# A change to a kernel

A Trainium2 kernel in raw Bass. Each change is traced through the code before it is run; then its result is given, and at the end why.

## The inputs

From the reference program:

~~~python
D_MODEL = 1024
BATCH = 1
SEQ = 256
DEPTH = 1
CTX_LEN = 256
GRID_W = 64
EPS = 1e-6
ATT_HEADS = 8
ATT_KV_HEADS = 2
ATT_GROUP = ATT_HEADS // ATT_KV_HEADS
HEAD_DIM = 128
ROPE_PAIRS_PER_AXIS = HEAD_DIM // 4
ROPE_THETA = 10000.0
Q_BLOCK = 128
GLA_HEADS = 4
GLA_DK = 64
GLA_DV = 128
GLA_RANK = 16
GLA_TAU = 16.0
GLA_CHUNK = 64
HY_WIDTH = 512
HY_ORDER = 2
HY_BANDS = 16
HY_EMB = 1 + 2 * HY_BANDS
HY_FFN = 64
HY_DECAY_SLOW = -math.log(1e-2) / 1.5
HY_DECAY_FAST = -math.log(1e-2) / 0.3
N_EXPERTS = 16
N_GROUPS = 4
EXPERTS_PER_GROUP = N_EXPERTS // N_GROUPS
TOP_K = 2
D_EXPERT = 512
N_BRANCH = 3
ATT_Q_W = ATT_HEADS * HEAD_DIM
ATT_KV_W = ATT_KV_HEADS * HEAD_DIM
GLA_K_W = GLA_HEADS * GLA_DK
GLA_V_W = GLA_HEADS * GLA_DV
KV_SPLITS = (ATT_KV_W, ATT_KV_W, GLA_K_W, GLA_V_W, 2 * GLA_RANK)
REST_SPLITS = (ATT_Q_W, GLA_K_W, GLA_V_W, 3 * HY_WIDTH, N_BRANCH * D_MODEL)
N_KV_COLS = sum(KV_SPLITS)
N_IN = N_KV_COLS + sum(REST_SPLITS)
DEPTH_2 = 2
PLE_DIM = 256
def setup_inputs(seed=0):
    out = dict(first_inputs(seed))
    for name, value in second_inputs(seed + 1).items():
        if name != "x":
            out[name + "_2"] = value
    return out
def setup_inputs(seed=0):
    import zlib
    import numpy as np
    out = dict(_drawn_inputs(seed))
    spreads = {}
    factors = {'q_norm_g': 8.0,
     'k_norm_g': 8.0,
     'gla_ba': 8.0,
     'gla_norm_g': 5.134,
     'hy_conv_b': 4.454,
     'hy_pos_b1': 8.0,
     'hy_sin_freq': 8.0,
     'hy_pos_b2': 5.719,
     'hy_decay': 2.85,
     'ab_q_norm_2': 8.0,
     'ab_kv_norm_2': 8.0,
     'c_subln_2': 8.0,
     'ffn_conv_b_2': 8.0}
    for name, (base, spread) in spreads.items():
        noise = np.random.default_rng([zlib.crc32(name.encode()), seed]).standard_normal(out[name].shape)
        drawn = base * np.exp(spread * noise) if base else spread * noise
        out[name] = jnp.asarray(drawn.astype(out[name].dtype))
    for name, factor in factors.items():
        out[name] = (out[name] * factor).astype(out[name].dtype)
    return out
~~~

## The kernel

This version passes the check below. Parts that the changes do not touch are left out, as marked.

~~~python
from collections import namedtuple
from contextlib import ExitStack
import math
import numpy as np
import concourse.bass as bass
from concourse import mybir
F32 = mybir.dt.float32
I32 = mybir.dt.int32
F32R = mybir.dt.float32r
ALU = mybir.AluOpType
ACT = mybir.ActivationFunctionType
AX = mybir.AxisListType
# ... lines 13 to 20 left out
RAW = 5
RAW_FIRST = 3
WS = 3
AHEAD = 2
# ... lines 25 to 32 left out
Q = (4, 5, 6, 7)
S = (2, 3)
# ... lines 35 to 44 left out
def shape_constants():
# ... lines 46 to 64 left out
    out |= {"Rax": rax, "Ra": ra, "Rb": rb}
# ... lines 66 to 81 left out
    small = ["ident", "ones", "freq", "negt", "row0", "rank", "fold", "eps", "Tf", "Tb", "SGf", "SGb", "SFf", "SFb",
             "Rax", "Ra", "Rb", "cosx", "sinx"]
    at, n = {}, 0
    for k in small:
        at[k] = (n, out[k].shape[1])
# ... lines 87 to 120 left out
for _s, _names in {"sums": ("ps", "tr", "rw", "gr"), "filter_pe": ("ang", "f", "hsm", "hf"),
                   "gla_pe": ("la", "cum", "ke", "kk", "ss", "gs", "go"), "gate_pe": ("rt", "gt", "gb", "tt", "cnt", "gx", "sg", "ptp", "scat", "crw", "rsb"),
                   "down": ("dn", "fd0", "fd1"), "filter_dve": ("anga", "angc", "F", "PM", "hsum", "HF"),
                   "gla_dve": ("GA1", "LAm", "LA", "KE", "KI", "SS", "AT", "YGLA"), "norm_dve": ("ABs", "sqs", "z", "var", "xn", "x1", "wor", "dnr", "pgm", "XRv", "RSS", "RWs", "CRW", "rrd", "xs2"),
                   "gate_dve": ("scr", "GH", "cntv", "idx", "P", "G4", "gates", "GD", "SGT", "GT", "XGl"),
                   "norm_act": ("ssq", "std", "mo", "G", "pga", "XRa", "RSB"), "gate_act": ("S3", "XGh", "PTs", "GB", "fg"), "expert_pe": ("hs", "ht", "ds", "ys"),
                   "filter_act": ("dec", "AB", "hid", "HFa"),
                   "gla_act": ("GKT", "GA", "GV", "LAe", "LAl", "GKK", "GQ", "EN", "KEe", "OG")}.items():
    SHARED.update({_n: _s for _n in _names})
class Book:
    def __init__(self, sem):
# ... lines 132 to 138 stand in the diff
        if not self.final and label not in self.value:
            return self.of(label[0]), 0, 0
        return self.of(label[0]), self.value[label], self.level[label]
    def bank(self, *label):
        return self.banks.get(label, 0)
    def load(self, name, n=1):
        return self.sem("ld_" + name), 16 * n
    def place(self, i):
        if len(self.places) <= i or self.placed_of != len(self.stream):
            wide = next((j for j, p in enumerate(self.stream) if p.place is not None), len(self.stream))
            order = list(range(RAW_FIRST, RAW)) + [(wide + j) % RAW_FIRST for j in range(RAW_FIRST)]
            self.places, count, last = [], [0] * RAW, [None] * RAW
            for j in range(max(i + 1, len(self.stream))):
                s = j % RAW_FIRST if j < wide else order[(j - wide) % RAW]
                count[s] += 1
                self.places.append((s, count[s], last[s]))
                last[s] = j
            self.placed_of = len(self.stream)
        return self.places[i]
# ... lines 158 to 163 stand in the diff
        return self.cuts().index(i) % WS if i < len(self.stream) else 0
    def before(self, i):
        n = self.cuts().index(i)
        return self.cuts()[n - WS] if n >= WS else None
class Program:
    def __init__(self, book, eng):
        self.book, self.eng, self.seen = book, eng, {}
        self.pieces, self.ahead = lambda: 0, lambda level: None
    def up(self, *label, by=1):
        b, s = self.book, SHARED.get(label[0], label[0])
        b.count[s] = b.count.get(s, 0) + by
        b.value[label], b.level[label] = b.count[s], self.pieces()
        return b.of(label[0]), by
    def wait_ge(self, sem, value, level=0):
        self.ahead(level)
        if value > self.seen.get(id(sem), 0):
            self.seen[id(sem)] = value
            self.eng.wait_ge(sem, value)
# ... lines 182 to 186 left out
class Memory:
# ... lines 188 to 203 left out
        at = nc.sbuf_base
        self.arena = sb("arena", ARENA)
        self.pairs = nc.alloc_sbuf_tensor_at("pairs", [128, ARENA], F32R, offset=at)
        self.bank = [ctx.enter_context(nc.psum_tensor(f"bank{i}", [128, 512], F32)) for i in range(8)]
        self.stat_at = {}
        self.lay_out()
    def f(self, o, n, split=None):
        assert o + n <= ARENA
        ap = self.arena[:, o:o + n]
        return ap if split is None else ap.rearrange("p (a b) -> p a b", a=split)
# ... lines 214 to 220 left out
    def cols(self, name, n):
        if name not in self.stat_at:
            o = sum(k for _, k in self.stat_at.values())
# ... lines 224 to 227 left out
    def C(self, name):
        o, n = CAT[name]
        return self.cst[:, o:o + n]
    def vcol(self, name, i=0, n=1):
        return self.vec[:, VOFF[name] + i:VOFF[name] + i + n]
    def lay_out(self):
# ... lines 234 to 311 left out
        self.P = self.pairs[:, 20424:21192].rearrange("p (i n) -> p i n", i=2)
# ... lines 313 to 319 left out
        self.AM, self.RRl = f(ARENA - 1280, 512), f(ARENA - 768, 512)
# ... lines 321 to 324 left out
        self.CSK = f(6144, 512, 2)
# ... lines 326 to 329 left out
        self.QT, self.KT, self.VV = f(b, 2048, 8), f(b + 2048, 2048, 8), f(b + 4096, 2048, 2)
        t1 = [f(512 * i, 512) for i in range(4)]
        e = [f(b + 6144 + 512 * i, 512) for i in range(8)]
        self.PT = [e[4], e[5]]
# ... lines 334 to 336 left out
        self.CQ, self.CSQ, self.CK = f(0, 768, 3), f(768, 768, 3), f(1536, 512, 2)
        self.CR, self.CRR = e[3][:, 0:256], e[3][:, 256:512]
        parts = lambda o, k: self.pairs[:, o:o + 256 * k].rearrange("p (k t) -> p k t", k=k)
        self.CQS = Op(parts(b + 3072, 3), parts(b + 1024, 3), None)
        self.CKS = Op(parts(b + 4608, 2), parts(b + 5632, 2), None)
        self.RNl = self.RNb + e[0:2]
# ... lines 343 to 353 stand in the diff
    return Op(X.hi[:, :, i * 128:i * 128 + 128], X.lo[:, :, i * 128:i * 128 + 128], X.ready)
def tensor_program(K, M, pe):
    P = Program(K, pe)
    at, up, C, D, bank = K.at, P.up, M.C, M.D, M.bank
    turn, held, taken, late, ahead = {}, {}, [0], [], [AHEAD]
    P.pieces = lambda: taken[0] + ahead[0]
    def mm(o, l, r, start, stop):
        return pe.matmul(o, l, r, start=start, stop=stop, skip_group_check=True)
    def mm3(o, l, r, start, stop):
        mm(o, l[0], r[0], start, False)
        mm(o, l[0], r[1], False, False)
        return mm(o, l[1], r[0], False, stop)
    def chain(o, sides):
        for i, (l, r) in enumerate(sides):
            last = mm(o, l, r, i == 0, i == len(sides) - 1)
# ... lines 369 to 371 left out
    def claim(label, free, among=Q):
        turn[among] = turn.get(among, 0) + 1
        b = among[turn[among] % len(among)]
        if b in held:
            P.wait_ge(*at(*held[b]))
        held[b], K.banks[label] = free, b
        return bank[b]
    def take(src, k0, nk, c0, n, raw=False, place=None):
        i = taken[0]
        taken[0] += 1
# ... lines 382 to 391 left out
        K.used[h.n] = label or ("used", h.n)
        inst.then_inc(*up(*K.used[h.n]))
    def group(name, m0, src, c0, nt, Xs, nk, free, width=128, banks=Q, hook=None, each=None):
        units = [(j, X) for j in range(nt) for X in Xs]
        n = nt * width
        per = min(PIECE // n, nk)
        outs = []
        for k0 in range(0, nk, per):
            kk = min(per, nk - k0)
            h = take(src, k0, kk, c0, n)
            for i in range((len(units) + 1) // 2):
                m = m0 + 2 * i // len(Xs)
                if k0 == 0:
                    outs.append(claim(("pj", name, m), free(m), banks))
                for u, (j, X) in enumerate(units[2 * i:2 * i + 2]):
                    c = slice(j * width, j * width + width)
                    for k in range(kk):
                        P.wait_ge(*at(*X.ready(k0 + k)))
                        last = mm3(outs[i][0:width, u * 256:u * 256 + 256], (h.hi[:, k, c], h.lo[:, k, c]),
                                   (X.hi[:, k0 + k, :], X.lo[:, k0 + k, :]), k0 + k == 0 and u == 0, k0 + k == nk - 1)
                if k0 + kk == nk and 2 * i + 2 < len(units):
                    last.then_inc(*up("pj", name, m))
                if each and 2 * i + 2 < len(units):
                    each()
            if k0 + kk == nk:
                leave(h, last, "pj", name, m)
            else:
                leave(h, last)
            if hook:
                hook()
            if each:
                each()
    def project(name, src, c0, tiles, Xs, nk, free, width=128, banks=Q, hook=None):
        per = 4 // len(Xs) if width == 128 else tiles
        for t0 in range(0, tiles, per):
            group(name, t0, src, c0 + t0 * width, min(per, tiles - t0), Xs, nk, free, width, banks, hook)
    def token_major(name, src, c0, n, blocks, nk, free, banks=Q, hook=None):
        per = 512 // n
        kp = min(PIECE // n, nk)
        outs = [claim(("pj", name, i), free(i), banks) for i in range(0, len(blocks), per)]
        for k0 in range(0, nk, kp):
            h = take(src, k0, kp, c0, n)
            for i, X in enumerate(blocks):
                for k in range(kp):
                    P.wait_ge(*at(*X.ready(k0 + k)))
                    last = mm3(outs[i // per][:, (i % per) * n:(i % per) * n + n],
                               (X.hi[:, k0 + k, :], X.lo[:, k0 + k, :]), (h.hi[:, k, :], h.lo[:, k, :]),
                               k0 + k == 0 and i % per == 0, k0 + k == nk - 1)
                if k0 + kp == nk and i % per == per - 1 and i + 1 < len(blocks):
                    last.then_inc(*up("pj", name, i + 1 - per))
                if hook and i + 1 < len(blocks):
                    hook()
            if k0 + kp == nk:
                leave(h, last, "pj", name, len(blocks) - per)
            else:
                leave(h, last)
            if hook:
                hook()
    def mod_columns():
        while late:
            c = late.pop(0)
# ... lines 453 to 456 left out
            for m in range(4):
                o = 512 * (c % 2) + 128 * m
                last = mm(bank[0][:, 2 * (4 * c + m):2 * (4 * c + m) + 2], M.mrow[0:4, o:o + 128], C("fold")[0:4, :],
                          True, True)
            last.then_inc(*up("modcol", c))
    def mod_chunk(c):
        for k0 in (0, 4):
# ... lines 464 to 467 left out
            for k in range(4):
                for i, x in enumerate((h.hi, h.lo)):
                    last = mm(o[:, :], M.sct[:, 4 * (k0 + k):4 * (k0 + k) + 128], x[:, k, :],
# ... lines 471 to 479 left out
    def mod_whole(c, k0, n, b):
        for k in range(k0, k0 + n):
# ... lines 482 to 486 left out
            last = mm(bank[b][:, :], M.sct[:, 4 * k:4 * k + 128].bitcast(F32), whole[0].hi[:, k % 4, :], k == 0, k == 7)
# ... lines 488 to 491 left out
    def turn_block(key, src, among=Q, parts=1, name=None):
        outs = [claim(("tr", key, j), ("lo", name, j) if name else ("mo", key, j), among) for j in range(4)]
# ... lines 494 to 502 left out
    def rows(key, w, X, nk, r0, tile, ready, first, last_, free, among, order, place=None, label=None, hook=None):
        def tiles(h, k0, i, q):
            if first and k0 == 0:
                claim(("rw", key, i, q), free(i, q), (among[2 * i + q],))
            for k in range(2):
# ... lines 508 to 510 left out
                last = mm3(bank[among[2 * i + q]][:, :], (X.hi[:, x, t], X.lo[:, x, t]), (h.hi[:, k, c], h.lo[:, k, c]),
                           first and k0 + k == 0, last_ and k0 + k == nk - 1)
            return last
        tail = max(0, nk - 4) if last_ else nk
        for k0 in range(0, tail, 2):
            h = take(w, r0 + k0, 2, 0, 1024, place=place)
            for i, q in order:
                last = tiles(h, k0, i, q)
            leave(h, last, *(label if k0 + 2 == nk else ()))
        if last_:
            pieces = [(take(w, r0 + k0, 2, 0, 1024, place=place), k0) for k0 in range(tail, nk, 2)]
            ahead[0] = 1
            for i, q in order:
                if hook and (i, q) == order[3]:
                    hook()
                for h, k0 in pieces:
                    last = tiles(h, k0, i, q)
                    if (i, q) == order[3] and k0 + 2 < nk:
                        leave(h, last)
                if (i, q) == order[3]:
# ... lines 531 to 533 left out
            ahead[0] = AHEAD
    def spread_row(c, among):
        o = claim(("gr", c), ("G", c), among)
# ... lines 537 to 539 left out
        mm(o[:, :], C("fold")[0:5, 0:1].broadcast_to([5, 128]), M.mrow[0:5, x:x + 512], True, True).then_inc(*up("gr", c))
    def norm_sums(key, rq, m, among=S):
        o = claim(("nss", key), ("nn", key), among)
        P.wait_ge(*at("nsq", key))
        for i in range(m):
            last = mm(o[:, i:i + 1], rq[:, 128 * i:128 * i + 128], C("ones")[:, 0:1], True, True)
        last.then_inc(*up("nss", key))
    def norm_spread(key, rr, n):
        P.wait_ge(*at("nro", key))
        P.wait_ge(*at("nrr", key))
        mm(bank[K.bank("nss", key)][:, 0:n], C("ones"), rr, True, True).then_inc(*up("nbc", key))
    def rotate(key, ready, R, src, parts, among=S):
        o = claim(("rot", key), ("rs", key), among)
        P.wait_ge(*at(*ready))
        n = src.shape[1]
        mm(o[0:parts, 0:n], R, src, True, True).then_inc(*up("rot", key))
    ahead[0] = 0
# ... lines 557 to 559 left out
    mm(o[0:64, 0:256], M.w1[0:33, :], M.pemb[0:33, :], True, True).then_inc(*up("ang", 0))
# ... lines 561 to 563 left out
    mm(o[0:64, 0:256], M.w2[0:64, :], M.hid[0:64, :], True, True).then_inc(*up("ang", 1))
    mod_whole(0, 0, 4, 1)
    for o_ in range(2):
        for i in range(2):
# ... lines 568 to 570 left out
            for q in (2 * o_, 2 * o_ + 1):
# ... lines 572 to 574 left out
                mm(o[:, :], M.hid[0:64, i * 128:i * 128 + 128], M.w3[0:64, q * 512:q * 512 + 512], True,
# ... lines 576 to 595 left out
    ahead[0] = AHEAD
# ... lines 597 to 599 left out
    W = D["w_in"]
    HL, HR = M.HL, M.HR
    def input_columns(c, *hooks):
        hooks = list(hooks)
        group(("u", c), 0, W, 3104 + 512 * c, 4, (HL,), 8, lambda m: ("uv", 4 * c + m + 1),
              hook=lambda: hooks.pop(0)())
# ... lines 606 to 625 left out
    def queries(m0, *hooks):
        hooks = list(hooks)
        group("aq", m0, W, 1312 + m0 * 128, 4, (HL,), 8, lambda m: ("rn", "aq", m), hook=lambda: hooks.pop(0)())
    def query_sums(m0, among):
        keys = [("aq", m0 + 2 * i) for i in range(2)]
        o = claim(("nss", keys[0]), ("nn", keys[1]), among)
        K.banks[("nss", keys[1])] = K.banks[("nss", keys[0])]
        for i, key in enumerate(keys):
            P.wait_ge(*at("nsq", key))
            for j in range(4):
                last = mm(o[:, 4 * i + j:4 * i + j + 1], M.RQq[i][:, 128 * j:128 * j + 128], C("ones")[:, 0:1], True, True)
            last.then_inc(*up("nss", key))
    def query_spread(m):
        before = ("aq", m - 2)
# ... lines 640 to 644 left out
    def query_turn(m, among):
        rotate(("aq", m), ("nn", ("aq", m)), C("Rax"), M.QR[:, m:m + 2, :].rearrange("p a t -> p (a t)"), 128, among)
# ... lines 647 to 664 left out
    project("ak", W, 0, 2, (HL, HR), 8, lambda m: ("rn", "ak", m))
# ... lines 666 to 668 left out
    steps = [lambda: [norm_sums(("ak", h), M.RQa[h], 4, (4 + h,)) for h in range(2)], lambda: query_turn(2, (2,)),
             lambda: [norm_spread(("ak", h), M.RRa[h], 512) for h in range(2)],
             lambda: [rotate(("ak", h), ("nn", ("ak", h)), C("Rax"), M.RNa[h][:, 0:256], 128) for h in range(2)]]
    token_major("av", W, 256, 256, tokens, 8, lambda i: ("VVa", i), (6, 7), lambda: steps.pop(0)())
    query_sums(4, (1,))
    def scores(u):
        h, i = u // 2, u % 2
        o = claim(("s", "a", u), ("ex", "a", u), (4 + u % 2,))
        P.wait_ge(*at("roped", ("ak", h // 4)))
# ... lines 678 to 685 stand in the diff
        last.then_inc(*up("pt", name, u))
    def weighed(u):
        h = u // 2
        o = claim(("y", "a", u), ("YA", "a", u), (2 + u % 2,))
        P.wait_ge(*at("VVa", 2))
        P.wait_ge(*at("PT", "a", u))
# ... lines 692 to 694 left out
    for i in range(16 + 3):
        if i < 16:
            scores(i)
        if 2 <= i < 16 + 2:
            flip("a", i - 2, M.Ea[(i - 2) % 3], (0, 1, 2, 3))
# ... lines 700 to 705 left out
    project("gk", W, 512, 2, (HL, HR), 8, lambda m: ("GKT", m))
    project("ga", W, 1184, 1, (HL, HR), 8, lambda m: ("GA", m))
    token_major("gv", W, 768, 512, tokens, 8, lambda i: ("GV", i))
    for i in range(4):
# ... lines 710 to 713 left out
        mm(o[:, :], M.GA[64:128, i * 128:i * 128 + 128], M.W2[64:128, :], True, True).then_inc(*up("la", i))
# ... lines 715 to 722 left out
    project("gq", W, 2336, 2, (HL,), 8, lambda m: ("GQ",))
    for d, name in enumerate(("Tf", "Tb")):
        o = claim(("cum", d), ("EN", d))
        P.wait_ge(*at("LA", 3))
        for j in range(2):
            for i in range(2):
                x, f = j * 256 + i * 128, d * 256 + j * 128
                last = mm(o[:, x:x + 128], M.LA[:, i, f:f + 128], C(name), True, True)
# ... lines 731 to 742 left out
    def states():
# ... lines 744 to 752 left out
        for n in range(3):
            for d in range(2):
# ... lines 755 to 757 left out
                for j in range(2):
                    last = mm(o[:, j * 256:j * 256 + 256], M.KE[r, c // 2, d, j * 128:j * 128 + 128],
# ... lines 760 to 762 left out
    group("og", 0, W, 2592, 4, (HL,), 8, lambda m: ("OG", m), banks=(2, 3), each=lambda: steps.pop(0)())
    def in_chunks(h):
# ... lines 765 to 768 left out
        for d in range(2):
            for i in range(2):
                x, t = (d * 2 + i) * 128, slice(i * 128, i * 128 + 128)
                last = mm(o[:, x:x + 128], M.EN[p, d, j, t], M.EP[p, d, j, t], True, True)
        last.then_inc(*up("gs", h))
    def gla_out(h):
# ... lines 775 to 777 left out
        if hh == 0:
            claim(("go", j), ("rn", "g", j), (2 + j,))
# ... lines 780 to 782 left out
        for i in range(2):
            for d in range(2):
                mm(o[:, x0 + i * 128:x0 + i * 128 + 128], M.GV[:, i, h * 128:h * 128 + 128], am[:, d, i, :],
# ... lines 786 to 788 left out
        for d in range(2):
            for c in range(4):
                last = mm(o[:, x0 + c * 64:x0 + c * 64 + 64], M.SS[p, d, j, c, :], M.EP[p, d, j, c * 64:c * 64 + 64],
# ... lines 792 to 805 left out
    def branch_gates(t0, steps):
        group("bg", t0, W, 4640 + 128 * t0, 4, (HL,), 8, lambda m: ("BG", m), banks=(6, 7) if t0 < 8 else Q,
              hook=lambda: steps.pop(0)())
    def long_branch(t0, step):
        group("hy", t0, D["w_br_hy"], 128 * t0, 4, (M.YH,), 4, lambda m: ("mt", 0, m), banks=(6, 7), hook=step)
# ... lines 811 to 816 left out
    def router_shift():
# ... lines 818 to 820 left out
        mm(o[:, 0:16], C("ones"), M.RSS, True, True).then_inc(*up("crw"))
# ... lines 822 to 841 left out
    H2S, H2T, A4, EX = M.H2S, M.H2T, (0, 1, 2, 3), ("moe_w_gate", "moe_w_up", "moe_w_down")
    def route(b, j):
# ... lines 844 to 848 left out
        for k in range(4 * j, 4 * j + 4):
            last = mm(o[:, 0:16], M.XR[:, k, b * 128:b * 128 + 128], M.RWs[:, k, :], k == 0, k == 7)
        if j:
            last.then_inc(*up("rt", b))
    def counts():
# ... lines 854 to 856 left out
        mm(o[:, 0:8], C("ones"), hot, True, True)
        mm(o[:, 8:16], C("SFb"), hot, True, True).then_inc(*up("cnt"))
# ... lines 859 to 866 left out
    def way_back():
        o = claim(("rsb",), ("RSB",), (2, 3))
        P.wait_ge(*at("rrd"))
        mm(o[:, 0:256], C("ones"), M.RRd, True, True).then_inc(*up("rsb"))
# ... lines 871 to 886 left out
    def spread():
# ... lines 888 to 893 left out
        for e0 in (0, 2):
            o = claim(("gb", e0), ("GB", e0), (0, 1))
            P.wait_ge(*at("GT"))
            for j in range(2):
                last = mm(o[:, j * 256:j * 256 + 256], C("ident")[0:4, e0 + j:e0 + j + 1].broadcast_to([4, 128]),
# ... lines 899 to 926 left out
        X = M.HDS[u % 2]
# ... lines 928 to 941 left out
    def scatter():
        for i in range(2):
            for q in range(2):
                o = claim(("rw", "dn", i, q), ("dnr", i, q), (2 * i + q,))
                P.wait_ge(*at("PTs", 1))
                for s in range(3):
                    P.wait_ge(*at("lo", "Y", (s, q)))
                    for x in (M.Y[s].hi, M.Y[s].lo):
                        last = mm(o[:, :], M.BACK[:, s, i * 128:i * 128 + 128], x[:, q, :], s == 0 and x is M.Y[s].hi, False)
# ... lines 951 to 973 left out
    def down(e):
        rows("dn", D[EX[2]][e::4], M.HD[e % 2], 4, 0, lambda k: k, lambda k: ("lo", f"HD{e}", k // 2),
                   False, e == 3, None, A4, HALVES, 3, ("dn", e))
    ahead[0] = 0
# ... lines 978 to 989 left out
    ahead[0] = AHEAD
# ... lines 991 to 1003 left out
    for e in range(1, 5):
        if e < 4:
            hidden(e)
        if e == 1:
            for c in (10, 11):
                spread_row(c, (2, 3))
# ... lines 1010 to 1018 stand in the diff
            last = mm(o[:, i * 256:i * 256 + 256], q[:, i * 128:i * 128 + 128], k, True, True)
        last.then_inc(*up(("s", "t")[b < 4], name, u))
    def weighed_half(name, u, col, among):
        o = claim(("y", name, u), ("YA", name, u), among)
        p = slice(64 * (u % 2), 64 * (u % 2) + 64)
        P.wait_ge(*at("PT", name, u))
        chain(o[p, 0:256], [(M.VV[:, j, col:col + 64], M.PT[u % 2][:, j * 256:j * 256 + 256])
# ... lines 1026 to 1029 left out
    def turn_tokens(key, name):
        ahead[0] = 1
        for b in range(2):
            for j in range(2):
                o = claim(("tr", key, b, j), ("lo", name, b, j), A4)
# ... lines 1035 to 1039 left out
        ahead[0] = AHEAD
    def ffn(i, X):
# ... lines 1042 to 1065 left out
        def down_rows(c, m0, nk):
            rows(("fd", i), wd, M.HFF, nk, m0, lambda k: (m0 + k) % 11, lambda k: ("lo", f"HFF{i}", m0 + k),
                 c == 0, c == 4, lambda b, q: ("z", ("ln", i, 1), b, q), A4, BLOCKS, None, (f"fd{i}", c))
# ... lines 1069 to 1077 left out
    def after_mixer(i, X):
# ... lines 1079 to 1083 left out
        rows(("pg", i), D["ple_w_gate"][i], X, 8, 0, lambda k: k, lambda k: ("lo", f"XSf{i}", 1, k // 4), True, True,
             lambda b, q: ("pga", i, b, q), A4, HALVES)
    mixed = [Op(M.XS.hi, M.XS.lo, lambda k: ("lo", "XSm0", k if k >= 4 else k // 2)), named(M.XS, "XSm1")]
    W = D["ab_w_in"]
    X = named(M.XS, "XS0")
    group("bq", 0, W, 0, 4, (X,), 8, lambda m: ("rn", "bq", m))
    group("bk", 0, W, 512, 4, (X,), 8, lambda m: ("rn", "bk", m),
          hook=(lambda hooks: lambda: hooks.pop(0)())([lambda: turn_group("bq", 0, C("Ra"), M.RNb), lambda: None]))
    token_major("bv", W, 1024, 512, [tokens_of(X, i) for i in range(2)], 8, lambda i: ("VV", "b", i))
    turn_group("bk", 0, C("Ra"), M.RNb)
    units = iter(range(8 + 3))
    def local_step():
        i = next(units)
        if i < 8:
# ... lines 1098 to 1100 left out
            pair_scores("b", i, M.QT[p, i // 2, :], M.KT[p, i // 2, :], 4 + i % 2, ("ms", i))
        if 2 <= i < 8 + 2:
            flip("b", i - 2, M.Eb[(i - 2) % 3], (0, 2, 1, 3))
        if i >= 3:
            P.wait_ge(*at("VV", "b", 1))
            weighed_half("b", i - 3, 64 * (i - 3), ((i - 3) % 2,))
    def latent_sums():
        o = claim(("nss", "latent"), ("nn", "latent"), (2,))
        P.wait_ge(*at("sqs"))
        for c, X2 in enumerate((M.CSQ, M.CSK)):
# ... lines 1111 to 1122 stand in the diff
    local_step()
    latent_sums()
    local_step()
    norm_spread("latent", M.RRl, 512)
    local_step()
    P.wait_ge(*at("CRz"))
    rotate(("kr", 0), ("CR",), C("Rb")[0:96, 0:96], M.CR[0:96, :], 96, (3,))
    local_step()
    ahead[0] = AHEAD
    local_step()
    def lq_turn(m0):
        for m in (m0, m0 + 2):
            rotate(("lq", m), ("rn", "lq", m), C("Rb")[0:96, 0:96], M.RNl[m // 2][0:96, :], 96, A4)
    CQS, CKS = named(M.CQS, "CQS"), named(M.CKS, "CKS")
    group("lq", 0, D["ab_w_q_up"], 0, 8, (CQS,), 3, lambda m: ("rn", "lq", m), width=96)
    h = take(D["ab_w_kv_up"], 0, 2, 0, 1024)
    for h0 in range(0, 8, 2):
        o = claim(("kn", h0), ("KTl", h0), A4)
# ... lines 1141 to 1150 left out
    for i in range(2):
        o = claim(("vl", i), ("VV", "l", i), Q)
# ... lines 1153 to 1159 left out
    for i in range(8 + 3):
        if i < 8:
# ... lines 1162 to 1164 left out
            pair_scores("l", i, M.QT[0:96, i, :], M.KT[0:96, i, :], 4 + i % 2, ("ex", "l", i))
        if 2 <= i < 8 + 2:
            flip("l", i - 2, M.Eb[(i - 2) % 3], (0, 2, 1, 3))
        if i >= 3:
            P.wait_ge(*at("VV", "l", 1))
# ... lines 1170 to 1172 left out
    W = D["c_w_qkv"]
    X = named(M.XC2, "XC2")
    order = [("cq", 0, 0), ("cq", 4, 512), ("ck", 0, 1024), ("ck", 4, 1536)]
    for n, (name, m0, c0) in enumerate(order):
        hooks = [lambda: None, lambda: None]
        if n:
            before, b0, _ = order[n - 1]
# ... lines 1180 to 1212 stand in the diff
    at, up, C, D, w = K.at, P.up, M.C, M.D, P.wait_ge
    n_cut = [0]
    def cut_until(level):
        while n_cut[0] < min(level, len(K.stream)):
            i = n_cut[0]
            n_cut[0] += 1
            p = K.stream[i]
            if not p.raw:
                n, both = p.nk * p.n, M.cut[K.slot(i)]
                w(*at("hi_w", i)[:2])
                v.tensor_tensor(both[:, PIECE:PIECE + n], M.raw[K.place(i)[0]][:, 0:n], both[:, 0:n].bitcast(F32),
                                ALU.subtract).then_inc(*up("lo_w", i))
    P.ahead, P.pieces = cut_until, lambda: n_cut[0]
# ... lines 1226 to 1240 left out
    def condition():
# ... lines 1242 to 1244 left out
        v.tensor_copy(M.sct[:, 32:156], M.sc[:, 0, 0:1].broadcast_to([128, 124])).then_inc(*up("v2"))
# ... lines 1246 to 1300 left out
    cut_until(3)
# ... lines 1302 to 1311 left out
    cut_until(5)
    filter_out(1)
    magnitudes()
    cut_until(8)
# ... lines 1316 to 1336 left out
    def input_columns(c):
        for m0 in (0, 2):
            src = M.bank[K.bank("pj", ("u", c), m0)]
            w(*at("uva", 4 * c + m0 + 1))
            for j in range(2):
                m = 4 * c + m0 + j
                conv(m, src[:, j * 256:j * 256 + 256], M.UV[:, m, :], "hy_conv_w", m, 24 + m, "uv", m)
    def products(o):
        for j in range(2):
            R, I = M.XF[:, j, :], M.XF[:, 2 + j, :]
# ... lines 1347 to 1353 left out
            v.tensor_tensor(M.YF[:, j, :], R, a, ALU.mult).then_inc(*up("v"))
# ... lines 1355 to 1357 left out
            v.tensor_tensor(M.YF[:, 2 + j, :], R, bb, ALU.mult).then_inc(*up("v"))
# ... lines 1359 to 1662 left out
    def places():
# ... lines 1664 to 1719 left out
    first = next((j for j, p in enumerate(K.stream) if p.place is not None), 0)
# ... lines 1721 to 1723 left out
    places()
# ... lines 1725 to 1733 left out
    cut_until(first + 1)
# ... lines 1735 to 1738 left out
    cut_until(first + 2)
# ... lines 1740 to 1826 left out
    cut_until(n_cut[0] + 1)
# ... lines 1828 to 1845 left out
    def turned(name, n_groups, dst, cos, sin, RN, RC, lo=0, hi=128, first=0):
        for m0 in range(first, n_groups, 4):
            for m in (m0, m0 + 2):
                x = RN[m // 2 % len(RN)]
                w(*at("rn", name, m))
                turn_cos(x[lo:hi, :] if hi < 128 else x, dst[lo:hi, m:m + 2, :] if hi < 128 else dst[:, m:m + 2, :],
                         cos[lo:hi, :], 2)
            for m in (m0, m0 + 2):
# ... lines 1854 to 1856 left out
    turned("bq", 4, M.QT, M.cosA, M.sinA, M.RNb, M.RCb)
    turned("bk", 4, M.KT, M.cosA, M.sinA, M.RNb, M.RCb)
    def masked(u):
        E = M.Eb[u % 3]
        w(*K.load("am"))
        w(*at("s", "b", u))
        if u >= 3:
            w(*at("pt", "b", u - 3))
        v.scalar_tensor_tensor(out=E, in0=M.bank[K.bank("s", "b", u)][:, :], scalar=0.125, in1=M.AM,
                               op0=ALU.mult, op1=ALU.add).then_inc(*up("ms", u))
        w(*at("ms", u))
        exponents("b", u, E, 2, 1.0)
    def counted(u):
        E = M.Eb[u % 3]
        w(*at("ex", "b", u))
# ... lines 1872 to 1889 stand in the diff
    w(*at("nbc", "latent"))
    for key, x, nk, gname, c0 in (("lq", M.CQ, 3, "ab_q_norm_2", 0), ("lk", M.CK, 2, "ab_kv_norm_2", 256)):
        for k in range(nk):
            v.scalar_tensor_tensor(out=x[:, k, :], in0=x[:, k, :], scalar=M.vcol(gname, k), in1=sums[:, c0:c0 + 256],
                                   op0=ALU.mult, op1=ALU.mult).then_inc(*(up("nn", "latent") if c0 and k == nk - 1 else
                                                                          up("pn", key, k)))
    w(*at("CR"))
    w(*at("rots", 1))
    v.tensor_tensor(M.CRR[64:96, :].unsqueeze(1), M.CR[64:96, :].unsqueeze(1), wide(M.cosB[64:96, :], 1),
# ... lines 1899 to 1903 left out
    turn_sin(("kr", 0), M.CRR[64:96, :].unsqueeze(1), M.sinB[64:96, :], M.RCb[0], 1, 64, 96)
# ... lines 1905 to 1907 left out
    turned("lq", 4, M.QT, M.cosB, M.sinB, M.RNl, M.RCb, 0, 96)
    w(*at("pj", "lq", 6))
    w(*at("roped", ("kr", 0)))
    v.tensor_copy(M.KT[64:96, :, :], wide(M.CRR[64:96, :], 8)).then_inc(*up("KTr"))
    turned("lq", 8, M.QT, M.cosB, M.sinB, M.RNl, M.RCb, 0, 96, 4)
    for i in range(8 + 1):
# ... lines 1914 to 1916 left out
        if i >= 1:
            w(*at("ex", "l", i - 1))
# ... lines 1919 to 2016 left out
    turned("cq", 8, M.QT, M.cosA, M.sinA, M.RNc, M.RCc)
    turned("ck", 8, M.KT, M.cosA, M.sinA, M.RNc, M.RCc)
    def differ(u):
        E, E2 = M.Ec[u % 3], M.E2c[u % 3]
        l, l2 = M.cols(("c", u, "l"), 2), M.cols(("e", u, "l"), 2)
        w(*at("ex", "c", u))
        w(*at("ex", "e", u))
        v.reciprocal(l2, l2).then_inc(*up("v"))
        v.reciprocal(l, l).then_inc(*up("v2"))
# ... lines 2026 to 2031 left out
        w(*at("v2"))
        w(*at("v"))
        for i in range(2):
            x = slice(i * 256, i * 256 + 256)
            v.scalar_tensor_tensor(out=E[:, x], in0=E[:, x], scalar=l[:, i:i + 1], in1=E2[:, x], op0=ALU.mult,
                                   op1=ALU.add).then_inc(*(up("en", "c", u) if i else up("v")))
    for i in range(8 + 5):
        if i < 8:
            w(*at("s", "c", i))
            exponents("c", i, M.bank[K.bank("s", "c", i)][:, :], 2, 0.125)
            w(*at("t", "c", i))
# ... lines 2043 to 2048 stand in the diff
            j = (i - 6) // 2
            x = M.MX[:, 2 * j:2 * j + 2, :]
            normed(("c", j), x.rearrange("p a t -> p (a t)"), SLN)
            cut_lo("XSm1", j, M.XS.lo[:, 2 * j:2 * j + 2, :], x, M.XS.hi[:, 2 * j:2 * j + 2, :])
    after_mixer(1)
def scalar_program(K, M, a):
    P = Program(K, a)
    at, up, C, D, w = K.at, P.up, M.C, M.D, P.wait_ge
    n_cut = [0]
    def cut_until(level):
        while n_cut[0] < min(level, len(K.stream)):
            i = n_cut[0]
            n_cut[0] += 1
            p = K.stream[i]
            if not p.raw:
                n = p.nk * p.n
                w(*K.landed(i))
                if K.before(i) is not None:
                    w(*at(*K.used.get(K.before(i), ("used", -1)))[:2])
                a.activation(M.cut[K.slot(i)][:, 0:n], M.raw[K.place(i)[0]][:, 0:n], ACT.Copy).then_inc(*up("hi_w", i))
    P.ahead, P.pieces = cut_until, lambda: n_cut[0]
# ... lines 2070 to 2104 left out
    cut_until(3)
# ... lines 2106 to 2128 left out
    cut_until(5)
    filter_out(1)
    cut_until(6)
    mod_row(1)
    cut_until(7)
    mod_row(2, 0)
    cut_until(8)
# ... lines 2136 to 2150 left out
    def input_columns(c):
        for m0 in (0, 2):
            w(*at("pj", ("u", c), m0))
            for j in range(2):
                m = 4 * c + m0 + j
                a.activation(M.UV[:, m, :], M.bank[K.bank("pj", ("u", c), m0)][:, j * 256:j * 256 + 256], ACT.Identity,
# ... lines 2157 to 2182 left out
    def norm_copy(name, m, x, rq, *free):
        key = (name, m)
        a.activation(x, M.bank[free[0]][:, 0:512], ACT.Copy).then_inc(*up("rn", name, m))
        w(*at("rn", name, m))
# ... lines 2187 to 2194 left out
    def queries(m0):
        for i in range(2):
            m = m0 + 2 * i
            w(*at("pj", "aq", m))
            norm_copy("aq", m, M.QR[:, m:m + 2, :].rearrange("p a t -> p (a t)"), M.RQq[i], K.bank("pj", "aq", m))
    def query_roots_of(m0):
        w(*at("nss", ("aq", m0 + 2)))
        for i in range(2):
            norm_root(("aq", m0 + 2 * i), query_roots[i], EPS, 4 * i)
# ... lines 2204 to 2209 left out
    for h in range(2):
        w(*at("pj", "ak", h))
        norm_copy("ak", h, M.RNa[h], M.RQa[h], K.bank("pj", "ak", h))
# ... lines 2213 to 2215 left out
    for i in (0, 2):
        w(*at("pj", "av", i))
        a.activation(M.VVa[:, i:i + 2, :], M.bank[K.bank("pj", "av", i)][:, :].rearrange("p (i n) -> p i n", i=2),
                     ACT.Copy).then_inc(*up("VVa", i))
    query_roots_of(4)
    def weights(name, u, src, E, g, scale, full=True):
# ... lines 2222 to 2224 left out
        for i in range(g):
            x = slice(i * n, i * n + n)
            label = up("ex", name, u) if i == g - 1 else up("a")
            if full:
                a.activation(E[:, x], src[:, x], ACT.Exp, bias=nm[:, i:i + 1], scale=scale,
                             accum_out=l[:, i:i + 1]).then_inc(*label)
            else:
                a.activation(E[:, x], src[:, x], ACT.Exp, bias=nm[:, i:i + 1], scale=scale).then_inc(*label)
    def flipped(name, u, PT):
        w(*at("pt", name, u))
        if u >= 2:
            w(*at("y", name, u - 2))
        a.activation(PT[u % 2], M.bank[K.bank("pt", name, u)][:, :], ACT.Copy).then_inc(*up("PT", name, u))
    for i in range(16 + 3):
        if i < 16:
            if i >= 3:
                w(*at("pt", "a", i - 3))
# ... lines 2242 to 2249 left out
    for m in range(2):
        w(*at("pj", "gk", m))
        a.activation(M.GKT[:, m, :], M.bank[K.bank("pj", "gk", m)][:, :], ACT.Copy).then_inc(*up("GKT", m))
    w(*at("pj", "ga", 0))
    a.activation(M.GA[96:128, :], M.bank[K.bank("pj", "ga", 0)][96:128, :], ACT.Copy).then_inc(*up("GA", 0))
    for i in range(4):
        w(*at("pj", "gv", i))
        a.activation(M.GV[:, i, :], M.bank[K.bank("pj", "gv", i)][:, :], ACT.Copy).then_inc(*up("GV", i))
# ... lines 2258 to 2262 left out
        a.activation(lw, lw, ACT.Exp, scale=-1.0).then_inc(*up("a"))
    w(*at("a"))
    for i in range(4):
        a.activation(M.LW[i], M.LW[i], ACT.Ln, bias=1.0).then_inc(*up("LAl", i))
# ... lines 2267 to 2271 left out
    a.activation(M.GQ, M.bank[K.bank("pj", "gq", 0)][:, :].rearrange("p (j t) -> p j t", j=2), ACT.Copy).then_inc(*up("GQ"))
# ... lines 2273 to 2292 left out
    def branch_gate(m, dst):
        w(*at("pj", "bg", m))
        a.activation(dst, M.bank[K.bank("pj", "bg", m)][:, :].rearrange("p (j t) -> p j t", j=2),
# ... lines 2296 to 2310 left out
    for j in range(4):
        if j == 2:
            w(*at("pj", "gl", 6))
# ... lines 2314 to 2342 left out
    first = next((j for j, p in enumerate(K.stream) if p.place is not None), 0)
    for k in range(8):
        if k in (3, 6):
            cut_until(first + k // 3)
# ... lines 2347 to 2435 left out
    def copied(name, m, dst, before=None, rows=128):
        w(*at("pj", name, m))
        if before:
            w(*at("roped", before))
        a.activation(dst[0:rows, :], M.bank[K.bank("pj", name, m)][0:rows, :], ACT.Copy).then_inc(*up("rn", name, m))
    def values(name, tag, dst):
        for i in range(2):
            w(*at("pj", name, i))
            a.activation(dst(i), M.bank[K.bank("pj", name, i)][:, :], ACT.Copy).then_inc(*up("VV", tag, i))
# ... lines 2445 to 2448 left out
    values("bv", "b", lambda i: M.VV[:, i, 0:512])
# ... lines 2450 to 2454 left out
    def latent(m0):
        w(*at("pj", "lc", m0))
        for j in range(min(2, 5 - m0)):
            a.activation(CQK[m0 + j], M.bank[K.bank("pj", "lc", m0)][:, j * 256:j * 256 + 256],
                         ACT.Copy).then_inc(*(up("LC", m0) if j or m0 == 4 else up("a")))
# ... lines 2460 to 2466 left out
    for i in range(8 + 3):
# ... lines 2468 to 2471 left out
        if 2 <= i < 8 + 2:
            flipped("b", i - 2, M.PT)
        if i >= 3:
            half_out("b", i - 3, (i - 3) // 2)
        if 3 <= i < 6:
            latent(2 * i - 6)
        if i == 5:
# ... lines 2479 to 2484 stand in the diff
        if i == 9:
            for name, x, nk, dst, key in (("CQS", M.CQ, 3, M.CQS, ("pn", "lq", 2)), ("CKS", M.CK, 2, M.CKS, ("nn", "latent"))):
                w(*at(*key))
                for j in range((nk + 1) // 2):
# ... lines 2489 to 2495 left out
    for h0 in range(0, 8, 2):
        w(*at("kn", h0))
        a.activation(M.KT[0:64, h0:h0 + 2, :], M.bank[K.bank("kn", h0)][0:64, :].rearrange("p (j t) -> p j t", j=2),
                     ACT.Copy).then_inc(*up("KTl", h0))
    for i in range(2):
        w(*at("vl", i))
        a.activation(M.VV[:, i, 0:512], M.bank[K.bank("vl", i)][:, :], ACT.Copy).then_inc(*up("VV", "l", i))
    for i in range(8 + 3):
        if i < 8:
            if i >= 3:
                w(*at("pt", "l", i - 3))
            weights("l", i, M.bank[K.bank("s", "l", i)], M.Eb[i % 3], 2, 96 ** -0.5)
        if 2 <= i < 8 + 2:
            flipped("l", i - 2, M.PT)
# ... lines 2510 to 2516 left out
    def layer_norm(i, which, dst):
# ... lines 2518 to 2523 left out
        def first(b, j):
# ... lines 2525 to 2528 left out
        first(0, 0)
        root(1)
        first(0, 1)
        first(1, 0)
        first(1, 1)
# ... lines 2534 to 2563 left out
                w(*at("rw", ("pg", i), b, q))
                a.activation(M.SGM[:, b, 512 * q:512 * q + 512], M.bank[K.bank("rw", ("pg", i), b, q)][:, :],
                             ACT.Sigmoid).then_inc(*up("pga", i, b, q))
    after_mixer(0)
    turned_parts("x3", "XC2", M.XC2)
# ... lines 2569 to 2584 stand in the diff
            norm_copy("c", j, M.MX[:, 2 * j:2 * j + 2, :].rearrange("p a t -> p (a t)"), M.RQc, 0)
        if i >= 5 and i % 2 == 1:
            norm_root(("c", (i - 5) // 2), roots[0], 1e-5)
        if i >= 5 and i % 2 == 0:
            j = (i - 6) // 2
# ... lines 2590 to 2593 left out
    P = Program(K, sp)
    at, up, D, w = K.at, P.up, M.D, P.wait_ge
# ... lines 2596 to 2603 left out
        if p.place is not None and p.place not in groups:
# ... lines 2605 to 2612 left out
        s, _, before = K.place(i)
# ... lines 2614 to 2628 left out
def gpsimd_program(K, M, g):
    P = Program(K, g)
    at, up, D, w = K.at, P.up, M.D, P.wait_ge
# ... lines 2632 to 2644 left out
    g.dma_start(M.AM, D["amask"]).then_inc(*up("ld_am", by=16))
    g.dma_start(M.LP.rearrange("p a b -> p (a b)"), D["c_lambda"].partition_broadcast(128)).then_inc(*up("ld_lp", by=16))
    for n, (i, which) in enumerate(((0, 0), (0, 1), (1, 0), (1, 1))):
# ... lines 2648 to 2662 left out
        M = Memory(nc, ctx, D, out)
        K = Book(sem)
# ... lines 2665 to 2669 left out
        K.count, K.final = {}, True
# ... lines 2671 to 2686 left out
def arrays(x):
# ... lines 2688 to 2694 left out
    blocks = lambda v: v.reshape(2, 128, 1024).transpose(1, 0, 2)
    d["xT"], d["ctxT"] = blocks(a["x"]), blocks(a["ctx"])
# ... lines 2697 to 2726 left out
~~~

## The check

Each version is built for the chip and then run in the instruction-level simulator with its race detector on. The run must end, and the outputs must be finite and agree with the reference within bounds. A version can fail by a data race, a semaphore race, a deadlock, NaN or inf, wrong values, a read of memory that it has not written, or a refusal by the build. The simulator fills memory that was never written with NaN and refuses most reads of bytes that still belong to an earlier tile.

## Change 1, to the kernel above

~~~diff
--- before.py
+++ after.py
@@ -132,7 +132,7 @@
         self.sem = sem
         self.value, self.level, self.banks, self.used = {}, {}, {}, {}
         self.stream, self.count, self.final = [], {}, False
-        self.places, self.placed_of = [], 0
+        self.places, self.placed_of, self.mark = [], 0, {}
     def of(self, family):
         return self.sem(SHARED.get(family, family))
     def at(self, *label):
@@ -158,6 +158,8 @@
     def landed(self, i):
         s, n, _ = self.place(i)
         return self.sem(f"raw{s}"), 16 * n
+    def from_mark(self, name, n):
+        return self.mark.get(name, 0) + n
     def cuts(self):
         return [i for i, p in enumerate(self.stream) if not p.raw]
     def slot(self, i):
@@ -343,11 +345,12 @@
         self.A0 = f(b, 1024, 2)
         self.HFF = pair(b + 1024, 11, "HFF")
         self.XC2 = pair(b + 6144, 8, "XC2")
-        self.Ec = [e[0], e[1], t1[0]]
-        self.E2c = [e[2], e[3], t1[1]]
+        self.Ec = [f(3072, 512), f(3584, 512), t1[0]]
+        self.E2c = [f(5120, 512), f(5632, 512), t1[1]]
+        self.PTc = [f(6144, 512), self.AM]
         self.RNc = [f(b + 10240, 512), t1[2]]
         self.RCc = [f(6656, 512), t1[3]]
-        self.RQc, self.RRc = f(b + 9216, 512), f(b + 9728, 512)
+        self.RQc, self.RRc = t1[2], t1[3]
 def named(op, name, per=2):
     return Op(op.hi, op.lo, lambda k: ("lo", name, k // per))
 def tokens_of(X, i):
@@ -678,8 +681,8 @@
         P.wait_ge(*at("KTa", h // 4))
         P.wait_ge(*at("roped", ("aq", h // 2 * 2)))
         mm(o[:, :], M.QTa[:, h, i * 128:i * 128 + 128], M.KTa[:, h // 4, :], True, True).then_inc(*up("s", "a", u))
-    def flip(name, u, E, order):
-        o = claim(("pt", name, u), ("PT", name, u), (6 + u % 2,))
+    def flip(name, u, E, order, b=None):
+        o = claim(("pt", name, u), ("PT", name, u), (b or 6 + u % 2,))
         P.wait_ge(*at("en", name, u))
         for j, x in enumerate(order):
             last = turned(o[:, j * 128:j * 128 + 128], E[:, x * 128:x * 128 + 128])
@@ -1010,9 +1013,9 @@
             scatter()
         down(e - 1)
     turn_block("x2", M.XT, parts=2, name="XS0")
-    def turn_group(name, m0, R, RN):
+    def turn_group(name, m0, R, RN, among=A4):
         for i in range(2):
-            rotate((name, m0 + 2 * i), ("rn", name, m0 + 2 * i), R, RN[(m0 // 2 + i) % 2], 128, A4)
+            rotate((name, m0 + 2 * i), ("rn", name, m0 + 2 * i), R, RN[(m0 // 2 + i) % 2], 128, among)
     def pair_scores(name, u, q, k, b, free):
         o = claim((("s", "t")[b < 4], name, u), free, (b,))
         for i in range(2):
@@ -1111,12 +1114,14 @@
             for i in range(2):
                 last = mm(o[:, 2 * c + i:2 * c + i + 1], X2[:, 0, 128 * i:128 * i + 128], C("ones")[:, 0:1], True, True)
         last.then_inc(*up("nss", "latent"))
-    ahead[0] = 1
+    ahead[0] = 0
+    K.mark["lc"] = taken[0]
     local_step()
     group("lc", 0, W, 1536, 4, (X,), 8, lambda m: ("LC", m), banks=(2, 3), each=local_step)
-    group("lc", 4, W, 2048, 1, (X,), 8, lambda m: ("LC", m), banks=(2,), each=local_step)
+    first = K.bank("pj", "lc", 0) or 2
+    group("lc", 4, W, 2048, 1, (X,), 8, lambda m: ("LC", m), banks=(first,), each=local_step)
     h = take(W, 0, 8, 1952, 256)
-    o = claim(("kr",), ("CR",), (3,))
+    o = claim(("kr",), ("CR",), (5 - first,))
     for k in range(8):
         last = mm3(o[0:96, 0:256], (h.hi[:, k, 160:256], h.lo[:, k, 160:256]), (X.hi[:, k, :], X.lo[:, k, :]), k == 0, k == 7)
     leave(h, last, "kr")
@@ -1180,33 +1185,41 @@
             hooks[0] = lambda before=before, b0=b0: turn_group(before, b0, C("Ra"), M.RNc)
         group(name, m0, W, c0, 4, (X,), 8, lambda m: ("rn", name, m), hook=lambda: hooks.pop(0)())
     blocks = [tokens_of(X, i) for i in range(2)]
-    token_major("cv", W, 2048, 512, blocks, 8, lambda i: ("VV", "c", i))
-    turn_group("ck", 4, C("Ra"), M.RNc)
-    token_major("cw", W, 2560, 512, blocks, 8, lambda i: ("VV", "d", i))
     def c_weighed(u):
         if u % 2 == 0:
             claim(("y2", u // 2), ("rn", "c", u // 2), (0,))
         x = 256 * (u % 2)
         P.wait_ge(*at("PT", "c", u))
-        P.wait_ge(*at("VV", "d", 1))
+        P.wait_ge(*at("VV", "c" if u < 4 else "d", 1))
         for j in range(2):
-            last = mm(bank[0][:, x:x + 256], M.VV[:, j, 128 * u:128 * u + 128], M.PT[u % 2][:, j * 256:j * 256 + 256],
+            last = mm(bank[0][:, x:x + 256], M.VV[:, j, 128 * u:128 * u + 128], M.PTc[u % 2][:, j * 256:j * 256 + 256],
                       j == 0 and u % 2 == 0, j == 1)
         last.then_inc(*up("y", "c", u))
-    for i in range(8 + 5):
+    differential_units = iter(range(8 + 5))
+    def differential_step():
+        i = next(differential_units)
         if i < 8:
             P.wait_ge(*at("roped", ("cq", i // 2 * 2)))
             P.wait_ge(*at("roped", ("ck", i // 2 * 2)))
             pair_scores("c", i, M.QT[0:64, i, :], M.KT[0:64, i, :], 4 + i % 2, ("ex", "c", i))
-            pair_scores("c", i, M.QT[64:128, i, :], M.KT[64:128, i, :], 2 + i % 2, ("ex", "e", i))
+            pair_scores("c", i, M.QT[64:128, i, :], M.KT[64:128, i, :], 2, ("ex", "e", i))
         if 2 <= i < 8 + 2:
-            flip("c", i - 2, M.Ec[(i - 2) % 3], (0, 2, 1, 3))
+            flip("c", i - 2, M.Ec[(i - 2) % 3], (0, 2, 1, 3), 6)
         if 3 <= i < 8 + 3:
             c_weighed(i - 3)
         if i >= 5 and i % 2 == 1:
             norm_sums(("c", (i - 5) // 2), M.RQc, 4, (1,))
         if i >= 5 and i % 2 == 0:
             norm_spread(("c", (i - 6) // 2), M.RRc, 512)
+    K.mark["cv"] = taken[0]
+    hooks = [lambda: turn_group("ck", 4, C("Ra"), M.RNc, (4, 5)), differential_step, differential_step, differential_step]
+    ahead[0] = 0
+    token_major("cv", W, 2048, 512, blocks, 8, lambda i: ("VV", "c", i), (3, 7), lambda: hooks.pop(0)())
+    token_major("cw", W, 2560, 512, blocks, 8, lambda i: ("VV", "d", i), (3, 7), differential_step)
+    for i in range(5):
+        differential_step()
+    ahead[0] = AHEAD
+    differential_step()
     after_mixer(1, M.XS)
 def vector_program(K, M, v):
     P = Program(K, v)
@@ -1872,18 +1885,22 @@
         divided("b", u, E, 2)
     LR = M.cols("latent_roots", 4)
     v.memset(M.CR[0:64, :], 0.0).then_inc(*up("CRz"))
+    def latent_squares():
+        w(*at("sq", "lk", 0))
+        v.tensor_tensor(M.CSQ[:, 0, :], M.CSQ[:, 0, :], M.CSQ[:, 1, :], ALU.add).then_inc(*up("v"))
+        v.tensor_tensor(M.CSK[:, 0, :], M.CSK[:, 0, :], M.CSK[:, 1, :], ALU.add).then_inc(*up("v2"))
+        w(*at("v"))
+        w(*at("v2"))
+        v.tensor_tensor(M.CSQ[:, 0, :], M.CSQ[:, 0, :], M.CSQ[:, 2, :], ALU.add).then_inc(*up("sqs"))
     for i in range(8 + 1):
+        if i == 6:
+            latent_squares()
         if i < 8:
             masked(i)
         if i >= 1:
             counted(i - 1)
-        if i == 6:
-            w(*at("sq", "lk", 0))
-            v.tensor_tensor(M.CSQ[:, 0, :], M.CSQ[:, 0, :], M.CSQ[:, 1, :], ALU.add).then_inc(*up("v"))
-            v.tensor_tensor(M.CSK[:, 0, :], M.CSK[:, 0, :], M.CSK[:, 1, :], ALU.add).then_inc(*up("v2"))
-            w(*at("v"))
-            w(*at("v2"))
-            v.tensor_tensor(M.CSQ[:, 0, :], M.CSQ[:, 0, :], M.CSQ[:, 2, :], ALU.add).then_inc(*up("sqs"))
+        if i in (1, 3, 5):
+            cut_until(K.from_mark("lc", 3 + i // 2))
         if i == 7:
             norm_spread("latent", LR, M.RRl)
     sums = M.bank[2]
@@ -2043,6 +2060,8 @@
             exponents("e", i, M.bank[K.bank("t", "c", i)][:, :], 2, 0.125)
         if 1 <= i <= 8:
             differ(i - 1)
+        if i in (1, 3, 6, 8):
+            cut_until(K.from_mark("cv", {1: 3, 3: 4, 6: 5, 8: 6}[i]))
         if i >= 5 and i % 2 == 1:
             norm_spread(("c", (i - 5) // 2), roots[0], M.RRc)
         if i >= 5 and i % 2 == 0:
@@ -2479,6 +2498,8 @@
             for key, x, x2, m in (("lq", M.CQ, M.CSQ, 2), ("lk", M.CK, M.CSK, 4)):
                 w(*at("LC", m))
                 a.activation(x2, x, ACT.Square).then_inc(*up("sq", key, 0))
+        if i in (0, 2, 4, 6):
+            cut_until(K.from_mark("lc", 3 + i // 2))
         if i == 6:
             w(*at("kr"))
             a.activation(M.CR[64:96, :], M.bank[K.bank("kr")][64:96, 0:256], ACT.Copy).then_inc(*up("CR"))
@@ -2569,16 +2590,20 @@
     order = [("cq", 0), ("cq", 2), ("cq", 4), ("cq", 6), ("ck", 0), ("ck", 2), ("ck", 4), ("ck", 6)]
     for n, (name, m) in enumerate(order):
         copied(name, m, M.RNc[n % 2], order[n - 2] if n >= 2 else None)
-    values("cv", "c", lambda i: M.VV[:, i, 0:512])
-    values("cw", "d", lambda i: M.VV[:, i, 512:1024])
     for i in range(8 + 5):
         if i < 8:
             if i >= 3:
                 w(*at("pt", "c", i - 3))
             weights("c", i, M.bank[K.bank("s", "c", i)], M.Ec[i % 3], 2, 0.125)
             weights("e", i, M.bank[K.bank("t", "c", i)], M.E2c[i % 3], 2, 0.125)
+        if i in (0, 2, 5, 7):
+            cut_until(K.from_mark("cv", {0: 3, 2: 4, 5: 5, 7: 6}[i]))
+        if i == 1:
+            values("cv", "c", lambda j: M.VV[:, j, 0:512])
+        if i == 5:
+            values("cw", "d", lambda j: M.VV[:, j, 512:1024])
         if 2 <= i < 8 + 2:
-            flipped("c", i - 2, M.PT)
+            flipped("c", i - 2, M.PTc)
         if i >= 4 and i % 2 == 0 and i < 8 + 3:
             j = (i - 4) // 2
             w(*at("y", "c", 2 * j + 1))
~~~

### Trace

1. Hunks in order.
- `Book` gains `mark` and `from_mark`, which index weight pieces.
- `lay_out`: `Ec` and `E2c` go to offsets 3072, 3584, 5120, 5632 plus `t1[0]`, `t1[1]`. `PTc` is 6144 and `AM`. `RQc`, `RRc` become `t1[2]`, `t1[3]`.
- `flip` gets an optional bank, and `turn_group` an optional bank set.
- The latent part uses `ahead[0] = 0`, `K.mark["lc"]`, and banks `first` and `5 - first`.
- The c part: 13 `differential_step`s are interleaved with `cv` and `cw` on banks (3, 7); the "t" scores use bank 2 alone, the flips bank 6.
- Vector: `latent_squares` moves ahead of `masked(6)`; explicit `cut_until` calls in both loops.
- Scalar: matching `cut_until` calls; `values` moves inside the loop; `flipped` uses `PTc`.

2. Small expressions. `b or 6 + u % 2` parses as `b or (6 + u % 2)`, so callers "a", "b", "l" keep banks 6/7 and "c" gets 6. `K.bank("pj", "lc", 0)` was set by the claim just before, so it is 2 or 3, and `5 - first` is the other. `mark` is not cleared by `K.count, K.final = {}, True`, and the stream gives the same index each pass.

3. Step counts. `take(W, 0, 8, 1952, 256)` fills a piece, so PIECE appears to be 2048. Group "lc" 0 has n = 512 and two pieces m, m+1 (m is the mark); `each` fires twice per piece, giving steps 1 to 4. Group "lc" 4 is piece m+2 and step 5; `kr` is piece m+3. Steps 6 to 10 follow. Total 1+4+1+5 = 11, matching `range(8 + 3)`. For c, `token_major` calls its hook four times: `turn_group` and steps 0 to 2 in "cv", steps 3 to 6 in "cw", then 7 to 11, then 12. Total 13, and the `hooks` list has exactly four entries.

4. Can the latent part deadlock with no lookahead? Pieces m and m+1 were covered by the earlier `turn_group("bk")`, whose level was taken+2.
- Scalar i=0 cuts to m+3: piece m+2 needs `used` of m-1, which is past. Vector i=1 makes the low half. PE needs m+2 only after step 4.
- Scalar i=2 cuts m+3: it needs `used` of m, and `leave(h, last)` precedes the `each()` that runs step 2. Vector i=3 follows, needing only step 3.
- Scalar i=4 cuts m+4: it needs m+1, left before step 4.
- Scalar i=6 cuts m+5: it needs m+2, left before step 5.

Vector's low half of m+5 has no explicit call. It comes with vector's `norm_spread("latent", LR, M.RRl)` at i=7, which waits for "nro"; that label's level is scalar's own count, m+6, because scalar's cut at i=6 stands before it. No cycle.

5. Bank order there. Group "lc" 4 claims `first`, held by ("LC", 0), which scalar gives at i=3. `kr` claims the other, held by ("LC", 2), given at i=4. If `first` is 3, `latent_sums` on bank 2 waits for CR. Scalar gives CR at i=6, needing `kr` and step 6, both before `latent_sums` on PE. With `first` 2 it waits for LC 4. `sums = M.bank[2]` still matches the claim `(2,)`.

6. `latent_squares` before `masked(6)`: it waits `sq lk 0`, issued by scalar at i=5 after LC 4. Scalar i=5 needs exponents 5 and step 5, both earlier than vector i=6. The CSQ adds are separated by waits on "v" and "v2" before `sqs`, as before. Ordered.

7. The c part, first trips, M being the mark. Who cuts M0 and M1? `pj ck` at the end of its group carries level M+2; scalar obeys it in `copied`, and vector inherits it through `rn ck`. `turn_group("ck", 4, ..., (4, 5))` can wait for `rn ck 6`, which needs only `roped ck 2`, whose rotation PE issued inside the previous group. Step 0 follows `leave` of M0. Step 1 waits `ex e 0` for bank 2, from scalar i=0. Scalar i=1 finishes weights 1 and then reads `pj cv` 0 and 1; `pj cv 1` is raised before step 2. The "cw" claims on 7 and 3 wait `VV c`, from that call. M2 is cut high at scalar i=0, low at vector i=1.

8. Middle trips. Step 3 needs `PT c 0`: scalar i=2 runs weights 2 (step 2 done), cuts M3 (needs `used` of M0, done), then `flipped(0)`. Vector i=3 makes M3's low half before PE uses it after step 4. Step 5 needs `rn c 0` for bank 0 and `nsq`; both come at scalar i=4, waiting `y c 1` from step 4. Scalar i=5 reads `pj cw` 0 and 1, raised before step 6. Step 7 is the first with `u = 4`, waiting `VV d 1`. Cuts M4 and M5 need `used` of M1 and M2, both past.

9. Last trips: flip 7 is in step 9, `c_weighed(7)` in step 10, the last `norm_sums` in step 11 and `norm_spread` in step 12. The explicit cuts reach M+6, equal to taken+AHEAD at the end, so the following pieces are ready.

10. PSUM sharing. Bank 2 is released by ("ex","e",i), after scalar's last read, and scalar's read follows vector's `exponents`. Banks 3/7 hold only cv/cw, 4/5 the ck 4 and ck 6 rotations and then scores, 6 flips, 0 outputs, 1 norms. The PSUM page of the Trainium skill says `first_mm` clears a whole bank per quadrant. In bank 0 only `j == 0 and u % 2 == 0` starts, so the odd unit overwrites clear bits in other columns. The flags are intact.

11. Memory aliases. `XC2` is `pair(b + 6144, 8)`, over `e[0]` to `e[7]`, and now stays live through "cw". Old `Ec`, `E2c`, `PT`, `RQc` and `RRc` lay in it; all five moved.
- Does `RQc` = `t1[2]` hit `RNc[1]`? Its last readers are the ck 6 rotation and `turn_cos`; scalar first writes it at i=4, after exponents that vector issues later than `turned`, and after PE's `y c 1`. Closed.
- `RRc` = `RCc[1]` is vector's own scratch, written again at i=5, after vector's own waits on "v" in `differ` have covered the turning.
- `AM` was last read by `masked(7)`, far behind.
- `Ec` slot 2 is `t1[0]`, `E2c` slot 2 `t1[1]`: unchanged.
- Reuse of `PTc` is guarded by `w(*at("y", name, u - 2))`, reuse of E by `pt c i-3`.

12. Offsets 3072 to 4096 and 5120 to 6144: the tenants sit in left-out lines of `lay_out`, and `MX`, the tables and the gains loaded by gpsimd are not placed in print. `CSK` at 6144 is latent-only and dead by then. What else lives there cannot be settled here. Skipping 4096 to 5120 fits a deliberate avoidance of something live.

13. Weighing: counts, piece cuts, bank claims and visible aliases close. The riskiest new access is the write of `Ec` at 3072 and `E2c` at 5120, with hidden neighbours; among printed ones it is `RQc` over `RNc[1]`, closed by `w(*at("y", "c", 2 * j + 1))` and the exponents order. The forecast is a pass, with the remaining risk in an unseen overlap.

Verdict before the run: it passes the check (chance of passing: 75 in 100).

### Result

The version passed the check.

## Why change 1 passed

A near version failed with a data race:

~~~text
RaceCondition: Single-core race (core 0)
WRITE(arena) without proper synchronization with prior op READ(pairs_50) which is PE instruction #7428, but this WRITE is only synchronized with PE instructions through #7426.
Prior Instruction I-8268 :  PE Matmult out=[dt.float32@bank7_set:[[512, 128], [1, 512]]] in=[dt.float32r@cut2_set+2048:[[4096, 128], [1, 512]], dt.float32r@pairs_50_set+16384:[[24320, 128], [1, 128]]] start_tensor_calc=False stop_tensor_calc=False tile_size=(128, 128) tile_position=(0, 0) 
[cut]
~~~

From that version to this one:

~~~diff
--- before.py
+++ after.py
@@ -346,9 +346,10 @@
         self.HFF = pair(b + 1024, 11, "HFF")
         self.XC2 = pair(b + 6144, 8, "XC2")
-        self.Ec = [e[0], e[1], t1[0]]
-        self.E2c = [e[2], e[3], t1[1]]
+        self.Ec = [f(3072, 512), f(3584, 512), t1[0]]
+        self.E2c = [f(5120, 512), f(5632, 512), t1[1]]
+        self.PTc = [f(6144, 512), self.AM]
         self.RNc = [f(b + 10240, 512), t1[2]]
         self.RCc = [f(6656, 512), t1[3]]
-        self.RQc, self.RRc = f(b + 9216, 512), f(b + 9728, 512)
+        self.RQc, self.RRc = t1[2], t1[3]
 def named(op, name, per=2):
     return Op(op.hi, op.lo, lambda k: ("lo", name, k // per))
@@ -1192,5 +1193,5 @@
         P.wait_ge(*at("VV", "c" if u < 4 else "d", 1))
         for j in range(2):
-            last = mm(bank[0][:, x:x + 256], M.VV[:, j, 128 * u:128 * u + 128], M.PT[u % 2][:, j * 256:j * 256 + 256],
+            last = mm(bank[0][:, x:x + 256], M.VV[:, j, 128 * u:128 * u + 128], M.PTc[u % 2][:, j * 256:j * 256 + 256],
                       j == 0 and u % 2 == 0, j == 1)
         last.then_inc(*up("y", "c", u))
@@ -2603,5 +2604,5 @@
             values("cw", "d", lambda j: M.VV[:, j, 512:1024])
         if 2 <= i < 8 + 2:
-            flipped("c", i - 2, M.PT)
+            flipped("c", i - 2, M.PTc)
         if i >= 4 and i % 2 == 0 and i < 8 + 3:
             j = (i - 4) // 2
~~~

`XC2` is `pair(b + 6144, 8, "XC2")`. That is 8 × 256 columns, high and low, or 4096 columns: exactly `e[0]` to `e[7]`. Before the change all "cv" and "cw" reads of it preceded the c scores on PE. Now `differential_step` runs inside those groups, so anything the loop writes without being ordered after those reads must lie outside `XC2`.

The near version kept `Ec`, `E2c` on `e[0]` to `e[3]`, `PT` on `e[4]`, `e[5]`, and `RQc`, `RRc` on `e[6]`, `e[7]`. Its message names a `WRITE(arena)` ordered only through PE #7426, against PE #7428, a matmul into bank 7 reading `pairs_50`. Bank 7 with a 512-column moving operand from `cut2` fits a "cv" or "cw" product; the writer's line is cut off, but the edit that cured the race moves only those buffers, so the write goes to one of them. A score's semaphore covers only the PE work before it, so it cannot protect later reads of `XC2`.

Here `self.Ec = [f(3072, 512), f(3584, 512), t1[0]]`, the matching `E2c`, `PTc` and `self.RQc, self.RRc = t1[2], t1[3]` leave `XC2` alone. `RQc` over `RNc[1]` is held by `w(*at("y", "c", 2 * j + 1))`: PE is in order and its rotations come earlier. The rule comes from the message and the code's layout.

The trace in hindsight. The forecast was right. Step 11 decided it: it found that `XC2` stays live through "cw" and that the five old names lay in it, which is the near version's fault. The counts hold on recount: 1+4+1+5 = 11 local steps, 3+4+5+1 = 13 differential steps, cuts up to M+6. Step 12 rested on left-out layout lines, and its remark about a deliberate avoidance of 4096 to 5120 was a guess. The result settles, for the simulator, that nothing live conflicts at 3072, 3584, 5120, 5632 or 6144. A chip run is not run.

To carry over. When a loop is interleaved with matmuls that used to finish before it, list every buffer the loop writes and check that none aliases an operand those matmuls still read.
